# A change to a kernel

A Trainium2 kernel in raw Bass for eight cores. Each change is traced through the code before it is run; then its result is given, and at the end why.

## The inputs

From the reference program:

~~~python
D_MODEL = 2048
BATCH = 4
SEQ = 2048
DEPTH = 1
HEAD_DIM = 128
N_Q_HEADS = 8
N_KV_HEADS = 2
Q_PER_KV = N_Q_HEADS // N_KV_HEADS
ATTN_WIDTH = N_Q_HEADS * HEAD_DIM
KV_WIDTH = N_KV_HEADS * HEAD_DIM
FOURIER_GROUPS = 8
FOURIER_GROUP_DIM = 128
FOURIER_WIDTH = FOURIER_GROUPS * FOURIER_GROUP_DIM
MIX_WIDTH = ATTN_WIDTH + FOURIER_WIDTH
IN_WIDTH = ATTN_WIDTH + 2 * KV_WIDTH + FOURIER_WIDTH
Q_BLOCK = 128
GRID_W = 64
ROPE_THETA = 10000.0
ROPE_PAIRS = HEAD_DIM // 4
D_FF = 5632
CONV_WIDTH = 3
EPS = 1e-6
kernel_name = "hybrid_attn_fourier_convffn_encoder"
def setup_inputs(seed: int = 0) -> dict:
    key = jax.random.key(seed)
    ks = jax.random.split(key, 16)
    f32 = jnp.float32
    def nrm(k, shape, fan_in):
        return jax.random.normal(k, shape, f32) * (fan_in ** -0.5)
    def gain(k, shape):
        return 1.0 + 0.02 * jax.random.normal(k, shape, f32)
    return {
        "x": jax.random.normal(ks[0], (BATCH, SEQ, D_MODEL), f32),
        "norm1_g": gain(ks[1], (DEPTH, D_MODEL)),
        "w_in": nrm(ks[2], (DEPTH, D_MODEL, IN_WIDTH), D_MODEL),
        "q_norm_g": gain(ks[3], (DEPTH, HEAD_DIM)),
        "k_norm_g": gain(ks[4], (DEPTH, HEAD_DIM)),
        "w_fmix": nrm(ks[5], (DEPTH, FOURIER_GROUPS, FOURIER_GROUP_DIM, FOURIER_GROUP_DIM), FOURIER_GROUP_DIM),
        "attn_out_g": gain(ks[6], (DEPTH, ATTN_WIDTH)),
        "fourier_out_g": gain(ks[7], (DEPTH, FOURIER_WIDTH)),
        "w_out": nrm(ks[8], (DEPTH, MIX_WIDTH, D_MODEL), MIX_WIDTH),
        "norm2_g": gain(ks[9], (DEPTH, D_MODEL)),
        "w_up": nrm(ks[10], (DEPTH, D_MODEL, 2 * D_FF), D_MODEL),
        "conv_w": nrm(ks[11], (DEPTH, CONV_WIDTH, 2 * D_FF), CONV_WIDTH),
        "conv_b": 0.01 * jax.random.normal(ks[12], (DEPTH, 2 * D_FF), f32),
        "w_down": nrm(ks[13], (DEPTH, D_FF, D_MODEL), D_FF),
        "final_g": gain(ks[14], (D_MODEL,)),
    }
~~~

## The kernel

This version passes the check below. Parts that the changes do not touch are left out, as marked.

~~~python
import collections
from contextlib import ExitStack
import numpy as np
import ml_dtypes
import concourse.bass as bass
import concourse.mybir as mybir
from concourse.bass_utils import run_bass_kernel_spmd
F32 = mybir.dt.float32
BF16 = mybir.dt.bfloat16
F8 = mybir.dt.float8e4
AF = mybir.ActivationFunctionType
ALU = mybir.AluOpType
AX = mybir.AxisListType
D = 2048
S = 2048
T = 1024
NOWN = T + 2
NF = 257
UT = T + 4
HD = 128
NH = 8
# ... lines 22 to 28 stand in the diff
NST = 4
WK_AT = [0, 1, 2, 4, 6, 8, 10, 12, 14, 16]
WV_AT = [0, 2, 4, 8, 12, 16]
POSTS = [("k", t, 0) for t in range(8)] + [("q", t, 0) for t in range(9)]
for _t in range(8):
    POSTS += [("q", _t, 1), ("k", 8 + _t, 0)]
POSTS.append(("q", 8, 1))
ROPE_ROWS = [t if kind == "k" else (t if t < 8 else 16) for kind, t, _ in POSTS]
RING = [("post", p) for p in range(4, 17)] + [("f", t) for t in range(8)]
RING += [("post", p) for p in range(17, 34)] + [("fold", i) for i in range(16)]
RING_OF = {what: n for n, what in enumerate(RING)}
# ... lines 40 to 66 left out
    at = {p: [] for p in range(NPAIR + LAG)}
# ... lines 68 to 100 left out
FILL_AT, LATER_AT, FILL_USERS, FILL_USER = _fill_plan()
# ... lines 102 to 107 left out
FILL_FREED = []
# ... lines 109 to 122 left out
def fill_freed_dve(what):
    who, value = FILL_FREED[FILL_USER[what]]
# ... lines 125 to 132 left out
PW = [(0, 342), (342, 342), (684, 342)]
W0_TILES = [(4, (2,)), (5, (3,)), (6, (2,)), (0, (2, 3)), (1, (0,)), (2, (1,)), (3, (2,)), (7, (4, 5))]
W0_ADDS = {4: (1,), 5: (2,), 6: (3,), 0: (4, 5), 1: (6,), 2: (7,), 3: (8,), 7: (9, 10)}
N_W0 = 10
W_UNITS = [(dc, wi) for cbk, wi in ((1, 0), (1, 1), (1, 2), (2, 0), (3, 0), (2, 1), (3, 1), (2, 2), (3, 2))
# ... lines 138 to 140 left out
def _wout_plan():
    sums, squares, parts = [], [], []
    waiting, todo = [], []
    for m, (dc, wi) in enumerate(W_UNITS):
        now = []
        if len(waiting) > (1 if dc > 12 else 0):
            now.append(waiting.pop(0))
# ... lines 148 to 152 left out
        else:
            squares.append([])
            waiting.append((dc, wi))
        parts.append(todo[:3])
        del todo[:3]
    assert waiting == [(14, 2), (15, 2)] and not todo
    return sums, squares, parts
W_SUMS, W_SQUARES, W_PARTS = _wout_plan()
SQF_ORDER = [u for us in W_SQUARES for u in us]
SQF_AT = {u: i for i, u in enumerate(SQF_ORDER)}
SQF_RING = {}
for _u in SQF_ORDER:
    if _u[0]:
        SQF_RING[_u] = len(SQF_RING)
U2_VALUE = {(0, k): k + 1 for k in range(16)}
# ... lines 168 to 197 stand in the diff
    if col0 == 512:
        return [(0, 1, 0, 1), (1, 127, 511, -1)]
    return [(0, 128, 1024 - col0, -1)]
def z_first(t):
    return (128 * (t - 4), 1) if t >= 4 else (1 + 128 * (3 - t), 2)
class Mark:
    def __init__(self, sem):
        self.sem = sem
        self.n = 0
    def up(self):
        self.n += 1
        return self.n
def build_program():
    nc = bass.Bass("TRN2", target_bir_lowering=False)
    def dram(name, shape, dt=F32, kind="ExternalInput"):
        return nc.dram_tensor(name, list(shape), dt, kind=kind).ap()
# ... lines 214 to 234 left out
    wup_d = dram("wup", [128, 22 * 8192])
    wdn_d = dram("wdn", [128, 44 * 2048])
# ... lines 237 to 240 left out
    with es:
        arena = es.enter_context(nc.sbuf_tensor("arena", [128, ARENA_BYTES // 4], F32))
        psum = es.enter_context(nc.psum_tensor("psum", [128, 4096], F32))
        def sem(name):
            return es.enter_context(nc.semaphore(name))
        def at(off, nbytes, dtype=F32, shape=None, **dims):
            ap = arena[:, off // 4:(off + nbytes + 3) // 4]
            if dtype != F32:
                ap = ap.bitcast(dtype)
            return ap.rearrange(shape, **dims) if shape else ap
        def ps(bank, n=512, off=0):
            return psum[:, bank * 512 + off:bank * 512 + off + n]
# ... lines 253 to 256 left out
        R_SLOT, R_F, R_Q, R_MIX, R_A, R_C = 0, 49152, 81920, 114944, 147840, 207744
        slots = [at(R_SLOT + i * 16384, 16384, BF16) for i in range(3)]
        slots_kc = [s_.rearrange("p (k c) -> p k c", c=512) for s_ in slots]
        ident = at(R_C, 256, BF16)
        cw = at(R_C + 256, 1056)
        cb = at(R_C + 1312, 352)
# ... lines 263 to 314 left out
        wx = at(R_A, 16384, BF16)
        wx_kc = wx.rearrange("p (k c) -> p k c", c=512)
        hT = at(R_F, 16 * 4104, F32, "p (k t) -> p k t", t=1026)
        fcp = at(R_F + 6 * 4104, 4096)
        sqj = at(R_F + 6 * 4104 + 4096, 2048, BF16)
        acc = at(R_A + 44800, 4104)
        rT = at(R_A + 48904, 4104)
        sqf = [at(R_A + 53008 + i * 1376, 1376) for i in range(2)]
        sqb3 = [at(R_A + 55760 + i * 688, 688, BF16) for i in range(3)]
# ... lines 324 to 334 stand in the diff
        accd = at(R_A + 21504, 2048)
        accdb = at(R_A + 23552, 1024, BF16)
        rd = [at(R_A + 24576 + i * 2048, 2048) for i in range(3)]
        def post_src(p):
            kind, t, _ = POSTS[p]
# ... lines 340 to 345 left out
        def post_col(p):
            kind, t, _ = POSTS[p]
# ... lines 348 to 350 left out
        d_g1, d_gk, d_gq, d_id, d_small = (sem(n_) for n_ in ("d_g1", "d_gk", "d_gq", "d_id", "d_small"))
        d_stg = [sem(f"d_stg{i}") for i in range(4)]
        d_wk = [sem(f"d_wk{i}") for i in range(9)]
        d_wv = [sem(f"d_wv{i}") for i in range(5)]
        d_rope = [sem(f"d_rope{i}") for i in range(4)]
        d_win0, d_win1, d_win3, d_win4 = (sem(f"d_win{i}") for i in (0, 1, 3, 4))
# ... lines 357 to 372 stand in the diff
        s_zD, s_on, s_sqr, s_ssum, s_atm = (sem(n_) for n_ in ("s_zD", "s_on", "s_sqr", "s_ssum", "s_atm"))
        s_ems, s_fn, s_sqh, s_hss, s_hf = (sem(n_) for n_ in ("s_ems", "s_fn", "s_sqh", "s_hss", "s_hf"))
# ... lines 375 to 381 stand in the diff
            w3 = slots_kc[0]
            w2 = slots_kc[1]
            for k in range(16):
                e.wait_ge(s_xcv, k + 1)
                if k in WK_AT:
                    e.wait_ge(d_wk[WK_AT.index(k)], 16)
# ... lines 388 to 395 left out
                e.matmul(ps(7, 1, 8)[0:66, :], xsq[k % 4][:, T:T + 66], onec, start=False, stop=k == 15,
                         skip_group_check=True).then_inc(s_xst, 1)
# ... lines 398 to 403 left out
            for k in range(16):
                if k in WV_AT:
                    e.wait_ge(d_wv[WV_AT.index(k)], 16)
# ... lines 407 to 410 left out
            def ring_tile(n):
# ... lines 412 to 416 left out
                else:
                    before, j = RING[n - 5]
# ... lines 419 to 448 left out
            def tail(j):
                _, rows, heads = post_src(j)
# ... lines 451 to 667 left out
            def first_block(t):
                banks = dict(W0_TILES)[t]
                edge = t in (0, 7)
                c0, n = (1 + t * 128 if t else 0), (129 if edge else 128)
# ... lines 672 to 723 left out
            def norm_sum(dc, wi):
                c0, n = PW[wi]
                b = 6 + wi % 2
                q = 4 * wi + dc - 12
                if dc == 12:
                    e.wait_ge(s_accb, wi + 1)
                    e.matmul(ps(b, n), ones, accb[:, c0:c0 + n], start=True, stop=False)
                e.wait_ge(s_sqb, q + 1)
                e.matmul(ps(b, n), ones, sqb3[q % 3][:, 0:n], start=False, stop=dc == 15).then_inc(s_smm, 1)
            for m_, (dc, wi) in enumerate(W_UNITS):
                c0, n = PW[wi]
                if (dc, wi) == (4, 0):
                    e.wait_ge(d_wx, 16)
                elif (dc, wi) == (8, 0):
                    e.wait_ge(d_wo2, 16)
                elif (dc, wi) == (12, 0):
                    e.wait_ge(d_wo3, 16)
                e.wait_ge(s_wh, (6, 7, 8, 5)[m_] if m_ < 4 else N_W0 + m_ - 3)
                w = wx_kc if dc < 8 else slots_kc[0 if dc < 12 else 1]
                for fc in range(16):
                    m = e.matmul(ps(m_ % 4, n), w[:, fc, (dc % 4) * 128:(dc % 4 + 1) * 128], mixT[:, fc, c0:c0 + n],
                                 start=fc == 0, stop=fc == 15)
# ... lines 746 to 833 stand in the diff
            def last_sum(wv, j):
                if wv == 1:
                    e.wait_ge(s_fb, j + 1)
                    e.matmul(ps(5, 320), ones, sqb[j % 4][:, 0:320], start=j == 0, stop=j == 15).then_inc(s_fm, 1)
# ... lines 838 to 842 left out
            for dc in range(16):
                e.wait_ge(s_fh, 16 + dc - 5)
                last_mms(ps(FIN_RING[(16 + dc) % 6], 320), dc, 512, 320, 0, nch).then_inc(s_fd, 1)
# ... lines 846 to 865 left out
        def _(e):
# ... lines 867 to 896 left out
            def post(p):
                kind, t, _ = POSTS[p]
# ... lines 899 to 962 left out
            def out_norm(i):
# ... lines 964 to 966 left out
                e.activation(junkq, pout, AF.Square, accum_out=stat[:, c:c + 1], saturate=False,
                             scale=RT_1024).then_inc(s_astep, 1)
# ... lines 969 to 1002 left out
            def norm_root(wi):
                c0, n = PW[wi]
                e.wait_ge(s_smm, 4 * wi + 4)
                e.activation(rT[:, c0:c0 + n], ps(6 + wi % 2, n), AF.Ln, bias=epsc, scale=1.0 / D).then_inc(s_astep, 1)
                e.wait_ge(s_astep, step.up())
                e.activation(rT[:, c0:c0 + n], rT[:, c0:c0 + n], AF.Exp, scale=-0.5).then_inc(s_rT, 1)
            e.wait_ge(s_wh, N_W0)
            for m_, (dc, wi) in enumerate(W_UNITS):
# ... lines 1011 to 1013 left out
                for d_, w_ in W_SQUARES[m_]:
                    c0, n = PW[w_]
                    hv = hT[:, d_, c0:c0 + n]
                    if d_ == 0:
                        e.activation(acc[:, c0:c0 + n], hv, AF.Square)
                        continue
                    if d_ > 3:
                        e.wait_ge(s_wh, W_ADD[(d_, w_)])
# ... lines 1022 to 1024 left out
                    e.activation(sqf[i % 2][:, 0:n], hv, AF.Square).then_inc(s_sqf, 1)
                if dc >= 12:
                    c0, n = PW[wi]
                    q = 4 * wi + dc - 12
                    e.wait_ge(s_wh, W_ADD[(dc, wi)])
                    if q >= 3:
# ... lines 1031 to 1051 stand in the diff
                e.activation(rd[wv][:, 0:n], ps(bank, n), AF.Ln, bias=epsc, scale=1.0 / D).then_inc(s_astep, 1)
                e.wait_ge(s_astep, step.up())
                e.activation(rd[wv][:, 0:n], rd[wv][:, 0:n], AF.Exp, scale=-0.5).then_inc(s_rd, 1)
            for dc in range(16):
# ... lines 1056 to 1058 left out
                e.activation(accd if dc == 0 else sqd[dc % 3], hT[:, dc, 1:513], AF.Square).then_inc(s_fq, 1)
            for dc in range(16):
# ... lines 1061 to 1066 left out
                e.activation(sqb[dc % 4][:, 0:320], hT[:, dc, 513:833], AF.Square).then_inc(s_fb, 1)
# ... lines 1068 to 1081 left out
        def _(e):
# ... lines 1083 to 1109 left out
            def post(p):
                bank, rows, heads = post_src(p)
                n = heads * 128
                _, r = post_ss(p)
# ... lines 1114 to 1268 left out
            def first_add(t):
                banks = dict(W0_TILES)[t]
                edge = t in (0, 7)
                c0, n = (1 + t * 128 if t else 0), (129 if edge else 128)
                for i, value in enumerate(W0_ADDS[t]):
                    a, b = (2 * i, 2 * i + 2) if edge else (0, 4)
                    hv = hT[:, a:b, c0:c0 + n]
# ... lines 1276 to 1312 left out
            def norm_part(wi, k):
                c0, n = PW[wi]
                dst, src, r_ = u2T[:, k, c0:c0 + n], hT[:, k, c0:c0 + n], rT[:, c0:c0 + n]
                if wi == 1:
                    dst = u2T[:, k, c0:c0 + 346].rearrange("p (s c) -> p s c", c=173)[:, :, 0:171]
                    src, r_ = src.rearrange("p (s c) -> p s c", c=171), r_.rearrange("p (s c) -> p s c", c=171)
                elif wi == 2:
                    dst = u2T[:, k, c0 + 2:c0 + 2 + n]
# ... lines 1321 to 1325 left out
                if (wi, k) == (1, 15):
                    e.wait_ge(s_u2, U2_VALUE[(1, 15)])
                    for to, at_ in ((513, 515), (514, 512)):
                        e.tensor_scalar(u2T[:, :, to:to + 1], u2T[:, :, at_:at_ + 1], hm[:, 1:2], None,
                                        ALU.mult).then_inc(s_u2, 1)
            e.wait_ge(d_small, 80)
            for m_, (dc, wi) in enumerate(W_UNITS):
                c0, n = PW[wi]
                hv = hT[:, dc, c0:c0 + n]
                if dc == 12:
                    e.wait_ge(s_acc, SQF_RING[(11, wi)] + 1)
                    e.tensor_copy(accb[:, c0:c0 + n], acc[:, c0:c0 + n]).then_inc(s_accb, 1)
                e.wait_ge(s_wu, m_ + 1)
                if wi == 0:
                    e.wait_ge(d_hx[dc], 16)
                e.tensor_tensor(hv, ps(m_ % 4, n), hv, ALU.add).then_inc(s_wh, 1)
                for d_, w_ in W_SQUARES[m_]:
                    if d_ == 0:
                        continue
                    s0, n_ = PW[w_]
                    i = SQF_RING[(d_, w_)]
                    if i:
                        e.wait_ge(s_acc, i)
                    e.wait_ge(s_sqf, i + 1)
                    e.tensor_tensor(acc[:, s0:s0 + n_], acc[:, s0:s0 + n_], sqf[i % 2][:, 0:n_],
# ... lines 1351 to 1381 stand in the diff
                e.tensor_tensor(hv, ps(FIN_RING[m_ % 6], (dc1 - dc0) * n).rearrange("p (d t) -> p d t", t=n), hv,
                                ALU.add).then_inc(s_fh, 1)
            def square_sum(j):
# ... lines 1385 to 1387 left out
                e.tensor_tensor(accd if j < 15 else accdb, accd, sqd[j % 3], ALU.add).then_inc(s_fa, 1)
            def scale_out(dc, wv):
                t0, n = FIN_W[wv]
                hv = hT[:, dc, 1 + t0:1 + t0 + n]
# ... lines 1392 to 1395 left out
                e.scalar_tensor_tensor(hv, hv, gFT[:, dc:dc + 1], rd[wv][:, 0:n], ALU.mult, ALU.mult).then_inc(s_y, 1)
# ... lines 1397 to 1418 left out
        def _(e):
            def weights(dst, src, done):
                e.dma_start(out=dst, in_=src, max_dma_last_dim=8192).then_inc(done, 16)
# ... lines 1422 to 1430 left out
            def table(r):
# ... lines 1432 to 1436 left out
                e.tensor_tensor(ropet[r % 4], ropet[r % 4], gq_bc if POSTS[r][0] == "q" else gk_bc,
                                ALU.mult).then_inc(s_rpm, 1)
# ... lines 1439 to 1446 left out
            weights(slots[2], win_d[:, 8192:2 * 8192], d_win1)
# ... lines 1448 to 1450 left out
            weights(slots[2], win_d[:, 3 * 8192:4 * 8192], d_win3)
            e.dma_start(out=wfb, in_=wf_d).then_inc(d_wf, 16)
            e.wait_ge(s_tile, tile_value(("fold", 15)))
            weights(slots[2], wout_d[:, 0:8192], d_wo0)
            e.wait_ge(s_z, 32)
            weights(wx, wout_d[:, 8192:2 * 8192], d_wx)
# ... lines 1457 to 1483 stand in the diff
            for k in (0, 2):
                e.dma_start(out=stg[k], in_=xo_d[:, k * NOWN:(k + 1) * NOWN]).then_inc(d_stg[k], 16)
            for k in range(4, 16):
                e.wait_ge(s_sq, k - 3)
# ... lines 1488 to 1532 left out
            def result(dc0, dc1, wv):
                t0, n = FIN_W[wv]
# ... lines 1535 to 1555 left out
def _const_tables(half):
    own, mir, oth, halo = _token_order(half)
    slots = np.concatenate([mir, oth])
# ... lines 1559 to 1570 left out
    for par in range(2):
        i = 2 * kk + par
        ang = 2.0 * np.pi * ((jj[:, None] * i[None, :]) % S) / S
        sg = np.where((jj + par) % 2 == 1, 1.0 - 2.0 * half, 1.0)[:, None] * (1.0 - 2.0 * par)
# ... lines 1575 to 1588 left out
    return np.concatenate([cc, ns], axis=1).astype(ml_dtypes.bfloat16)
# ... lines 1590 to 1592 left out
def _tile_rows(w, ncols_blk):
# ... lines 1594 to 1596 left out
    a = w.reshape(nk, 128, nb, ncols_blk).transpose(1, 2, 0, 3)
    return np.ascontiguousarray(a).reshape(128, nb * nk * ncols_blk)
def prep_inputs(x, norm1_g, w_in, q_norm_g, k_norm_g, w_fmix, attn_out_g, fourier_out_g, w_out, norm2_g,
# ... lines 1600 to 1603 left out
    w_out0 = np.asarray(w_out, f32)[0]
    w_up0 = np.asarray(w_up, f32)[0]
    w_dn0 = np.asarray(w_down, f32)[0]
    conv_w0 = np.asarray(conv_w, f32)[0]
# ... lines 1608 to 1623 stand in the diff
    ccs = _channel_dft()
    ident = np.eye(128, dtype=f32).astype(ml_dtypes.bfloat16)
    tabs = [_const_tables(0), _const_tables(1)]
    common = {
        "ccs": ccs, "ident": ident,
        "g1T": np.ascontiguousarray(np.asarray(norm1_g, f32)[0].reshape(16, 128).T),
        "g2T": np.ascontiguousarray(np.asarray(norm2_g, f32)[0].reshape(16, 128).T),
        "gFT": np.ascontiguousarray(np.asarray(final_g, f32).reshape(16, 128).T),
        "gaT": np.ascontiguousarray(np.asarray(attn_out_g, f32)[0].reshape(8, 128).T), "gfT": np.ascontiguousarray(np.asarray(fourier_out_g, f32)[0].reshape(8, 128).T),
        "gq2": _with_swap(q_norm_g), "gk2": _with_swap(k_norm_g),
        "cb": cb_t, "wf": wf_t, "win": win_t, "wout": wout_t, "wup": wup_t, "wdn": wdn_t,
    }
    in_maps = []
    for c in range(8):
        b, half = c // 2, c % 2
# ... lines 1639 to 1654 left out
def kernel(**inputs):
# ... lines 1656 to 1661 left out
    for c in range(8):
        b, half = c // 2, c % 2
# ... lines 1664 to 1666 left out
~~~

## The check

Each version is built for the chip and then run in the instruction-level simulator with its race detector on. The run must end, and the outputs must be finite and agree with the reference within bounds. A version can fail by a data race, a semaphore race, a deadlock, NaN or inf, wrong values, a read of memory that it has not written, or a refusal by the build. The simulator fills memory that was never written with NaN and refuses most reads of bytes that still belong to an earlier tile.

## Change 1, to the kernel above

~~~diff
--- before.py
+++ after.py
@@ -22,7 +22,7 @@
 DFF = 5632
 NCH = DFF // 128
 EPS = 1e-6
-FFB = [(0, 12), (12, 12), (24, 12), (36, 8)]
+BLOCKS = [(0, 4), (4, 8), (12, 8), (20, 8), (28, 8), (36, 8)]
 SCALE = 1.0 / float(np.sqrt(HD))
 RT_HD = 1.0 / float(np.sqrt(HD))
 RT_1024 = 1.0 / float(np.sqrt(1024))
@@ -168,30 +168,46 @@
 U2_VALUE.update({(1, k): 17 + k for k in range(16)})
 U2_VALUE["edges"] = 34
 U2_VALUE.update({(2, k): 35 + k for k in range(16)})
-UD_LOADS = []
-UD_STEPS = []
-for _fb, (_c0, _n) in enumerate(FFB):
-    _first = _c0 // 2 + (1 if _fb else 0)
-    for _b in range(_first, (_c0 + _n) // 2):
-        UD_STEPS.append(("up", _b))
-    if _fb < 3:
-        UD_STEPS.append(("up", (_c0 + _n) // 2))
-    UD_STEPS.append(("down", _fb))
-for _kind, _i in UD_STEPS:
-    UD_LOADS += [("up", _i, 0)] if _kind == "up" else [("down", _i, q) for q in range(4 if _i < 3 else 2)]
-UD_AT = {w: r for r, w in enumerate(UD_LOADS)}
+PRODUCTS = ("m1", "m6", "m7", "m5", "m2", "m3", "m4")
+QUADS = ("11", "12", "21", "22")
+TAPS = [QUADS] + [("22", "11", "12", "21")] * (NCH - 1)
+def product_value(c, name):
+    return QUADS.index(name) + 1 if c == 0 else 4 + 7 * (c - 1) + PRODUCTS.index(name) + 1
+def tap_value(c, quad):
+    return 4 * c + TAPS[c].index(quad) + 1
+def conv_value(c, quad):
+    return 8 * c + 2 * TAPS[c].index(quad) + 2
+def sum_value(c, quad):
+    return 3 * (c - 1) + ("22", "12", "21").index(quad) + 1
+N_DOWN = 32 * (len(BLOCKS) - 1)
+DOWN_PLACES = (0, 2, 4, 5, 3)
+def _down_plan():
+    plan = {c: [] for c in range(NCH)}
+    n = 0
+    for b in range(1, len(BLOCKS)):
+        c0, size = BLOCKS[b]
+        counts = [4] * size if b < len(BLOCKS) - 1 else [5, 5, 5, 5, 5, 5, 2, 0]
+        for i, count in enumerate(counts):
+            for place in sorted(DOWN_PLACES[:count]):
+                plan[c0 + i].append((place, n))
+                n += 1
+    assert n == N_DOWN
+    return plan
+DOWN_PLAN = _down_plan()
+def down_at(c, place):
+    return [n for p, n in DOWN_PLAN[c] if p == place]
+def down_loads_at(c):
+    return [n // 4 + 1 for _, n in DOWN_PLAN[c] if n % 4 == 0 and 2 <= n // 4 + 1 < N_DOWN // 4]
+def down_col(load):
+    c0, n = BLOCKS[load // 8]
+    return c0 * 2048 + (load % 8) * n * 256
+def last_col(q):
+    return BLOCKS[-1][0] * 2048 + q * BLOCKS[-1][1] * 512
+def act_slot(c):
+    return c % 16
 FIN_W = ((0, 512), (512, 320), (832, 192))
 FIN_RING = (6, 7, 0, 1, 2, 3)
 Y_AFTER = (2, 2, 3, 3, 3, 3, 2, 0)
-def ud_slot(r):
-    return (2 + r) % 3
-def ud_value(r):
-    return 16 * (r // 3 + 1)
-def down_col(fb, q):
-    c0, n = FFB[fb]
-    return (c0 * 4 + q * n) * 512
-def act_slot(c):
-    return c % 16
 def own_map(col0):
     if col0 < 512:
         return [(0, 128, 512 + col0, 1)]
@@ -324,11 +340,28 @@
         accb = at(R_A + 57824, 2052, BF16)
         u2T = at(R_A, 32 * UT, BF16, "p (k t) -> p k t", t=UT)
         actT = at(R_MIX, 32768, BF16, "p (c t) -> p c t", t=1024)
-        tmps = [at(R_A + 32 * UT + i * 4112, 4112) for i in range(2)]
-        sg = at(R_A + 32 * UT + 8224, 4096)
-        tmp3 = [t_[:, 0:1026].rearrange("p (w c) -> p w c", c=342) for t_ in tmps]
-        tmp2 = [t_.rearrange("p (s c) -> p s c", c=514)[:, :, 0:512] for t_ in tmps]
-        sg2 = sg.rearrange("p (s c) -> p s c", c=512)
+        u_a = [[u2T[:, 8 * j:8 * j + 8, 514 * i:514 * i + 514] for j in range(2)] for i in range(2)]
+        t_a = [at(R_A + 32896 + i * 8224, 8224, BF16, "p (k t) -> p k t", t=514) for i in range(3)]
+        S1, S2, S4 = t_a
+        S3 = u_a[1][0]
+        up_w = [at(R_SLOT + 32768 + i * 8192, 8192, BF16, "p (q k c) -> p q k c", q=4, c=128) for i in range(2)]
+        T1, T2, T4 = (at(R_SLOT + i * 2048, 2048, BF16, "p (k c) -> p k c", c=128) for i in range(3))
+        down_w = [at(R_SLOT + 8192 + i * 4096, 4096, BF16, "p (j c) -> p j c", c=256) for i in range(2)]
+        last_w = [at(R_SLOT + off, 8192, BF16, "p (j c) -> p j c", c=512) for off in (8192, 32768, 40960, 0)]
+        gate, value = (at(R_SLOT + 16384 + i * 4096, 4096, F32, "p (h t) -> p h t", h=2) for i in range(2))
+        m1s = [at(R_SLOT + 24576 + i * 2064, 2064, F32, "p (s c) -> p s c", c=258) for i in range(2)]
+        u2s = at(R_SLOT + 28704, 2064, F32, "p (s c) -> p s c", c=258)
+        ws = at(R_A + 57568, 2064, F32, "p (s c) -> p s c", c=258)
+        def group(g):
+            return psum[:, 1024 * g:1024 * g + 1024].rearrange("p (s c) -> p s c", c=512)[:, :, 0:258]
+        def quad_src(c, quad):
+            if c == 0:
+                return group(QUADS.index(quad))
+            return {"11": group(0), "12": m1s[c % 2], "21": u2s, "22": ws}[quad]
+        def quad_dst(quad):
+            return (gate if quad[1] == "1" else value)[:, int(quad[0]) - 1].rearrange("p (s c) -> p s c", c=256)
+        def quad_channel(c, quad):
+            return c if quad[1] == "1" else NCH + c
         sqd = [at(R_A + i * 2048, 2048) for i in range(3)]
         sqb = [at(R_A + 6144 + i * 768, 768, BF16) for i in range(4)]
         hg = at(R_A + 9216, 12288, F32, "p (k t) -> p k t", t=192)
@@ -357,16 +390,18 @@
         d_wf, d_dft, d_ccs, d_rk, d_gain = (sem(n_) for n_ in ("d_wf", "d_dft", "d_ccs", "d_rk", "d_gain"))
         d_wo0, d_wx, d_wo2, d_wo3 = (sem(n_) for n_ in ("d_wo0", "d_wx", "d_wo2", "d_wo3"))
         d_hx = [sem(f"d_hx{i}") for i in range(16)]
-        d_ud = [sem(f"d_ud{i}") for i in range(3)]
+        d_up = [sem(f"d_up{i}") for i in range(2)]
+        d_dn = [sem(f"d_dn{i}") for i in range(2)]
+        d_last = [sem(f"d_last{i}") for i in range(4)]
         d_y = [sem(f"d_y{i}") for i in range(4)]
         s_xst, s_tile, s_trn, s_ab = (sem(n_) for n_ in ("s_xst", "s_tile", "s_trn", "s_ab"))
         s_s, s_pv, s_z, s_om = (sem(n_) for n_ in ("s_s", "s_pv", "s_z", "s_om"))
-        s_w0, s_wu, s_smm, s_up, s_dn = (sem(n_) for n_ in ("s_w0", "s_wu", "s_smm", "s_up", "s_dn"))
+        s_w0, s_wu, s_smm, s_m, s_dn = (sem(n_) for n_ in ("s_w0", "s_wu", "s_smm", "s_m", "s_dn"))
         s_fd, s_fs, s_fm = (sem(n_) for n_ in ("s_fd", "s_fs", "s_fm"))
         s_sq, s_r1, s_fev, s_r, s_tail = (sem(n_) for n_ in ("s_sq", "s_r1", "s_fev", "s_r", "s_tail"))
         s_foc, s_abe, s_exp, s_zA = (sem(n_) for n_ in ("s_foc", "s_abe", "s_exp", "s_zA"))
         s_afin, s_eroot, s_fnm, s_hroot = (sem(n_) for n_ in ("s_afin", "s_eroot", "s_fnm", "s_hroot"))
-        s_sqf, s_sqb, s_rT, s_ct, s_sg = (sem(n_) for n_ in ("s_sqf", "s_sqb", "s_rT", "s_ct", "s_sg"))
+        s_sqf, s_sqb, s_rT, s_m1, s_ct, s_sg = (sem(n_) for n_ in ("s_sqf", "s_sqb", "s_rT", "s_m1", "s_ct", "s_sg"))
         s_fq, s_fb, s_rd, s_astep = (sem(n_) for n_ in ("s_fq", "s_fb", "s_rd", "s_astep"))
         s_const, s_xcv, s_v1, s_fevD = (sem(n_) for n_ in ("s_const", "s_xcv", "s_v1", "s_fevD"))
         s_qn, s_rot, s_qr, s_fo, s_fold = (sem(n_) for n_ in ("s_qn", "s_rot", "s_qr", "s_fo", "s_fold"))
@@ -375,7 +410,8 @@
         s_wh, s_acc, s_accb, s_u2 = (sem(n_) for n_ in ("s_wh", "s_acc", "s_accb", "s_u2"))
         s_cv, s_act, s_dh, s_fh, s_fa, s_y, s_vstep = (sem(n_) for n_ in ("s_cv", "s_act", "s_dh", "s_fh", "s_fa",
                                                                          "s_y", "s_vstep"))
-        s_rpm = sem("s_rpm")
+        s_ts, s_u2s, s_ws, s_quad, s_tv = (sem(n_) for n_ in ("s_ts", "s_u2s", "s_ws", "s_quad", "s_tv"))
+        s_rpm, s_tp = sem("s_rpm"), sem("s_tp")
         block = es.enter_context(nc.Block())
         @block.tensor
         def _(e):
@@ -746,88 +782,113 @@
                 m.then_inc(s_wu, 1)
                 for unit in W_SUMS[m_]:
                     norm_sum(*unit)
-            def up_sweep(c, gv, wi):
-                c0 = 342 * wi
-                w = slots[ud_slot(UD_AT[("up", c // 2, 0)])].rearrange("p (k j c) -> p k j c", j=4, c=128)
+            def first_quad(quad, half):
+                i, j = int(quad[0]) - 1, int(quad[1]) - 1
+                c0 = 514 * i + 256 * half
                 for k in range(16):
-                    if c == 0:
-                        if (wi, gv) == (0, 0):
-                            if k == 9:
-                                norm_sum(14, 2)
-                                norm_sum(15, 2)
-                            if k == 0 or k > 8:
-                                e.wait_ge(s_u2, U2_VALUE[(1, max(k, 8))])
-                        elif (wi, gv, k) == (1, 0, 0):
-                            e.wait_ge(s_u2, U2_VALUE["edges"])
-                        elif (wi, gv) == (2, 0):
-                            e.wait_ge(s_u2, U2_VALUE[(2, k)])
-                    m = e.matmul(ps(3 * gv + wi, 344), w[:, k, 2 * (c % 2) + gv, :], u2T[:, k, c0:c0 + 344],
-                                 start=k == 0, stop=k == 15)
-                if wi == 2:
-                    m.then_inc(s_up, 1)
-            def up_block(b):
-                r = UD_AT[("up", b, 0)]
-                e.wait_ge(d_ud[ud_slot(r)], ud_value(r))
-                for c in (2 * b, 2 * b + 1):
-                    if c == 0:
-                        e.wait_ge(s_wh, N_W0 + len(W_UNITS) - 3)
-                        for wi in range(3):
-                            for gv in range(2):
-                                if (wi, gv) == (0, 1):
-                                    e.wait_ge(s_wh, N_W0 + len(W_UNITS))
-                                up_sweep(c, gv, wi)
-                        continue
-                    for gv in range(2):
-                        e.wait_ge(s_cv, 4 * (c - 1) + 2 * gv + 2)
-                        for wi in range(3):
-                            up_sweep(c, gv, wi)
-            def down_block(fb):
-                cbase, nch = FFB[fb]
-                e.wait_ge(s_act, cbase + nch)
-                for q in range(4):
-                    r = UD_AT[("down", fb, q)]
-                    w = slots[ud_slot(r)][:, 0:nch * 512].rearrange("p (j c) -> p j c", c=512)
-                    e.wait_ge(d_ud[ud_slot(r)], ud_value(r))
-                    for i in range(8):
-                        n = 32 * fb + 8 * q + i
-                        if n >= 2:
-                            e.wait_ge(s_dh, n - 1)
-                        t0 = 512 * (i % 2)
-                        for j in range(nch):
-                            m = e.matmul(ps(6 + n % 2), w[:, j, (i // 2) * 128:(i // 2 + 1) * 128],
-                                         actT[:, act_slot(cbase + j), t0:t0 + 512], start=j == 0, stop=j == nch - 1)
-                        m.then_inc(s_dn, 1)
-            for kind, i in UD_STEPS:
-                if kind == "up":
-                    up_block(i)
-                elif i < 3:
-                    down_block(i)
-            cbase, nch = FFB[3]
-            def last_w(dc):
-                r = UD_AT[("down", 3, dc // 8)]
-                w4 = slots[ud_slot(r)].rearrange("p (q j c) -> p q j c", q=2, c=512)
-                return w4[:, (dc // 4) % 2]
+                    if (quad, half) == ("11", 0):
+                        if k == 0:
+                            e.wait_ge(s_u2, U2_VALUE[(0, 15)])
+                        if k == 9:
+                            norm_sum(14, 2)
+                            norm_sum(15, 2)
+                    elif (quad, half) == ("21", 0):
+                        e.wait_ge(s_u2, U2_VALUE[(2, k)])
+                    m = e.matmul(group(QUADS.index(quad))[:, half, :], up_w[0][:, 2 * (k // 8) + j, k % 8, :],
+                                 u2T[:, k, c0:c0 + 258], start=k == 0, stop=k == 15)
+                if half == 1:
+                    m.then_inc(s_m, 1)
+            e.wait_ge(d_up[0], 16)
+            e.wait_ge(s_wh, N_W0 + len(W_UNITS))
+            first_quad("11", 0)
+            first_quad("12", 0)
+            e.wait_ge(s_u2, U2_VALUE["edges"])
+            first_quad("11", 1)
+            first_quad("12", 1)
+            first_quad("21", 0)
+            first_quad("22", 0)
+            first_quad("21", 1)
+            first_quad("22", 1)
+            def product(g, tokens, weights, first, last):
+                for k in range(8):
+                    for h in range(2):
+                        m = e.matmul(group(g)[:, h, :], weights[:, k, :], tokens[:, k, 256 * h:256 * h + 258],
+                                     start=first and k == 0, stop=last and k == 7, skip_group_check=True)
+                m.then_inc(s_m, 1)
+            def down_tile(n):
+                load = n // 4
+                cbase, nch = BLOCKS[n // 32]
+                if n % 4 == 0:
+                    e.wait_ge(d_dn[load % 2], 16 * (load // 2 + 1))
+                if n % 32 == 0:
+                    e.wait_ge(s_act, 2 * (cbase + nch))
+                if n >= 2:
+                    e.wait_ge(s_dh, n - 1)
+                w = down_w[load % 2]
+                c0, t0 = 128 * (n // 2 % 2), 512 * (n % 2)
+                for j in range(nch):
+                    m = e.matmul(ps(6 + n % 2), w[:, j, c0:c0 + 128], actT[:, act_slot(cbase + j), t0:t0 + 512],
+                                 start=j == 0, stop=j == nch - 1)
+                m.then_inc(s_dn, 1)
+            for c in range(1, NCH):
+                w = up_w[c % 2]
+                e.wait_ge(d_up[c % 2], 16 * (c // 2 + 1))
+                e.wait_ge(s_cv, conv_value(c - 1, "11"))
+                product(0, u_a[0][0], w[:, 0], True, False)
+                for n in down_at(c, 0):
+                    down_tile(n)
+                if c == 1:
+                    e.wait_ge(s_ts, 2)
+                    e.wait_ge(s_cv, conv_value(0, "12"))
+                else:
+                    e.wait_ge(s_quad, sum_value(c - 1, "12"))
+                e.wait_ge(s_tv, 2 * c)
+                product(1, S2, T2, True, False)
+                if c == 1:
+                    e.wait_ge(s_ts, 3)
+                    e.wait_ge(s_cv, conv_value(0, "21"))
+                else:
+                    e.wait_ge(s_quad, sum_value(c - 1, "21"))
+                e.wait_ge(s_tp, 2 * c - 1)
+                product(2, S3, w[:, 1], True, False)
+                for n in down_at(c, 2):
+                    down_tile(n)
+                e.wait_ge(s_u2s, c)
+                product(1, S1, T1, False, False)
+                for n in down_at(c, 3):
+                    down_tile(n)
+                e.wait_ge(s_m1, c)
+                product(0, u_a[0][1], w[:, 2], False, True)
+                for n in down_at(c, 4):
+                    down_tile(n)
+                if c == 1:
+                    e.wait_ge(s_ts, 4)
+                e.wait_ge(s_quad, sum_value(c, "22"))
+                product(1, S4, w[:, 3], False, True)
+                for n in down_at(c, 5):
+                    down_tile(n)
+                e.wait_ge(s_ws, c)
+                e.wait_ge(s_tp, 2 * c)
+                product(2, u_a[1][1], T4, False, True)
+            cbase, nch = BLOCKS[-1]
             def last_mms(out, dc, t0, n, j0, j1):
-                w3_ = last_w(dc)
                 for j in range(j0, j1):
-                    m = e.matmul(out, w3_[:, j, (dc % 4) * 128:(dc % 4 + 1) * 128],
+                    m = e.matmul(out, last_w[dc // 4][:, j, (dc % 4) * 128:(dc % 4 + 1) * 128],
                                  actT[:, act_slot(cbase + j), t0:t0 + n], start=j == 0, stop=j == nch - 1)
                 return m
-            r = UD_AT[("down", 3, 0)]
-            e.wait_ge(d_ud[ud_slot(r)], ud_value(r))
-            e.wait_ge(s_dh, 96)
-            e.wait_ge(s_act, NCH - 1)
+            e.wait_ge(d_last[0], 16)
+            e.wait_ge(s_dh, N_DOWN)
+            e.wait_ge(s_act, 2 * (NCH - 1))
             for dc in range(4):
                 if dc == 2:
-                    e.wait_ge(s_cv, 4 * (NCH - 1) + 2)
+                    e.wait_ge(s_cv, conv_value(NCH - 1, "11"))
                 last_mms(ps(FIN_RING[dc]), dc, 0, 512, 0, nch - 1)
-            e.wait_ge(s_act, NCH)
+            e.wait_ge(s_act, 2 * NCH)
             for dc in range(4):
                 last_mms(ps(FIN_RING[dc]), dc, 0, 512, nch - 1, nch).then_inc(s_fd, 1)
             for dc in range(4, 16):
-                if dc == 8:
-                    r = UD_AT[("down", 3, 1)]
-                    e.wait_ge(d_ud[ud_slot(r)], ud_value(r))
+                if dc % 4 == 0:
+                    e.wait_ge(d_last[dc // 4], 16)
                 if dc >= 6:
                     e.wait_ge(s_fh, dc - 5)
                 last_mms(ps(FIN_RING[dc % 6]), dc, 0, 512, 0, nch).then_inc(s_fd, 1)
@@ -1031,21 +1092,42 @@
                         e.wait_ge(s_smm, q - 2)
                     e.activation(sqb3[q % 3][:, 0:n], hT[:, dc, c0:c0 + n], AF.Square).then_inc(s_sqb, 1)
             norm_root(2)
+            def tap(c, quad):
+                ch = quad_channel(c, quad)
+                if c:
+                    e.wait_ge(s_act, 2 * (c - 1) + int(quad[0]))
+                e.activation(quad_dst(quad), quad_src(c, quad)[:, :, 1:257], AF.Identity, bias=cb[:, ch:ch + 1],
+                             scale=cw[:, 3 * ch + 1:3 * ch + 2]).then_inc(s_ct, 1)
+            def silu(c, quad):
+                e.wait_ge(s_cv, conv_value(c, quad))
+                e.activation(quad_dst(quad), quad_dst(quad), AF.Silu).then_inc(s_sg, 1)
             e.wait_ge(d_small, 80)
-            for c in range(NCH):
-                for gv in range(2):
-                    ch = gv * NCH + c
-                    e.wait_ge(s_up, 2 * c + gv + 1)
-                    if c:
-                        if gv:
-                            e.wait_ge(s_act, c)
-                        else:
-                            e.wait_ge(s_sg, c)
-                    pf3 = psum[:, 1536 * gv:1536 * gv + 1536].rearrange("p (w c) -> p w c", c=512)
-                    e.activation(tmp3[gv], pf3[:, :, 1:343], AF.Identity, bias=cb[:, ch:ch + 1],
-                                 scale=cw[:, 3 * ch + 1:3 * ch + 2]).then_inc(s_ct, 1)
-                e.wait_ge(s_cv, 4 * c + 2)
-                e.activation(sg2, tmp2[0], AF.Silu).then_inc(s_sg, 1)
+            for quad in QUADS:
+                e.wait_ge(s_m, product_value(0, quad))
+                tap(0, quad)
+            silu(0, "11")
+            silu(0, "21")
+            for c in range(1, NCH):
+                if c > 1:
+                    silu(c - 1, "11")
+                    e.wait_ge(s_quad, sum_value(c - 1, "21"))
+                    tap(c - 1, "21")
+                e.wait_ge(s_m, product_value(c, "m1"))
+                if c > 2:
+                    e.wait_ge(s_cv, conv_value(c - 2, "12"))
+                e.activation(m1s[c % 2], group(0), AF.Copy).then_inc(s_m1, 1)
+                if c > 1:
+                    silu(c - 1, "21")
+                e.wait_ge(s_quad, sum_value(c, "22"))
+                tap(c, "22")
+                e.wait_ge(s_m, product_value(c, "m2"))
+                tap(c, "11")
+                e.wait_ge(s_quad, sum_value(c, "12"))
+                tap(c, "12")
+            silu(NCH - 1, "11")
+            e.wait_ge(s_quad, sum_value(NCH - 1, "21"))
+            tap(NCH - 1, "21")
+            silu(NCH - 1, "21")
             e.activation(dmy[0:1, 1:2], onec[0:1], AF.Exp)
             def final_root(wv, bank):
                 n = FIN_W[wv][1]
@@ -1351,31 +1433,86 @@
                                     ALU.add).then_inc(s_acc, 1)
                 for part in W_PARTS[m_]:
                     norm_part(*part)
+            def weight_sums(c):
+                w = up_w[c % 2]
+                e.wait_ge(d_up[c % 2], 16 * (c // 2 + 1))
+                if c > 1:
+                    e.wait_ge(s_m, product_value(c - 1, "m5"))
+                e.tensor_tensor(T1, w[:, 1], w[:, 0], ALU.subtract).then_inc(s_tv, 1)
+                e.wait_ge(s_tv, 2 * c - 1)
+                if c > 1:
+                    e.wait_ge(s_tp, 2 * (c - 1))
+                e.tensor_tensor(T2, w[:, 3], T1, ALU.subtract).then_inc(s_tv, 1)
+            weight_sums(1)
             for k in range(16):
                 norm_part(2, k)
-            def conv(c):
-                for gv in range(2):
-                    ch = gv * NCH + c
-                    pf3 = psum[:, 1536 * gv:1536 * gv + 1536].rearrange("p (w c) -> p w c", c=512)
-                    e.wait_ge(s_ct, 2 * c + gv + 1)
-                    e.scalar_tensor_tensor(tmp3[gv], pf3[:, :, 0:342], cw[:, 3 * ch:3 * ch + 1], tmp3[gv], ALU.mult,
-                                           ALU.add).then_inc(s_cv, 1)
-                    e.wait_ge(s_cv, 4 * c + 2 * gv + 1)
-                    e.scalar_tensor_tensor(tmp3[gv], pf3[:, :, 2:344], cw[:, 3 * ch + 2:3 * ch + 3], tmp3[gv], ALU.mult,
-                                           ALU.add).then_inc(s_cv, 1)
-                e.wait_ge(s_cv, 4 * c + 4)
-                e.wait_ge(s_sg, c + 1)
-                e.tensor_tensor(actT[:, act_slot(c), :].rearrange("p (s c) -> p s c", c=512), tmp2[1], sg2,
+            def conv(c, quad):
+                ch = quad_channel(c, quad)
+                src, dst = quad_src(c, quad), quad_dst(quad)
+                e.wait_ge(s_ct, tap_value(c, quad))
+                e.scalar_tensor_tensor(dst, src[:, :, 0:256], cw[:, 3 * ch:3 * ch + 1], dst, ALU.mult,
+                                       ALU.add).then_inc(s_cv, 1)
+                e.wait_ge(s_cv, conv_value(c, quad) - 1)
+                e.scalar_tensor_tensor(dst, src[:, :, 2:258], cw[:, 3 * ch + 2:3 * ch + 3], dst, ALU.mult,
+                                       ALU.add).then_inc(s_cv, 1)
+            def gated(c, i):
+                e.wait_ge(s_cv, conv_value(c, f"{i + 1}2"))
+                e.wait_ge(s_sg, 2 * c + i + 1)
+                e.tensor_tensor(actT[:, act_slot(c), 512 * i:512 * i + 512], value[:, i], gate[:, i],
                                 ALU.mult).then_inc(s_act, 1)
-            for kind, i in UD_STEPS:
-                if kind == "up":
-                    conv(2 * i)
-                    conv(2 * i + 1)
-                elif i < 3:
-                    for n in range(32 * i, 32 * i + 32):
-                        hv = hT[:, (n // 2) % 16, 1 + 512 * (n % 2):513 + 512 * (n % 2)]
-                        e.wait_ge(s_dn, n + 1)
-                        e.tensor_tensor(hv, ps(6 + n % 2), hv, ALU.add).then_inc(s_dh, 1)
+            def down_adds(c, place):
+                for n in down_at(c, place):
+                    hv = hT[:, (n // 2) % 16, 1 + 512 * (n % 2):513 + 512 * (n % 2)]
+                    e.wait_ge(s_dn, n + 1)
+                    e.tensor_tensor(hv, ps(6 + n % 2), hv, ALU.add).then_inc(s_dh, 1)
+            e.wait_ge(s_u2, U2_VALUE[(2, 15)])
+            e.tensor_tensor(S1, u_a[1][0], u_a[1][1], ALU.add).then_inc(s_ts, 1)
+            e.wait_ge(s_ts, 1)
+            e.tensor_tensor(S2, S1, u_a[0][0], ALU.subtract).then_inc(s_ts, 1)
+            conv(0, "11")
+            conv(0, "12")
+            gated(0, 0)
+            e.wait_ge(s_m, product_value(0, "21"))
+            e.tensor_tensor(S3, u_a[0][0], u_a[1][0], ALU.subtract).then_inc(s_ts, 1)
+            conv(0, "21")
+            conv(0, "22")
+            e.tensor_tensor(S4, u_a[0][1], S2, ALU.subtract).then_inc(s_ts, 1)
+            for c in range(1, NCH):
+                if c > 1:
+                    e.wait_ge(s_m, product_value(c - 1, "m4"))
+                    e.tensor_tensor(u2s, group(2), u2s, ALU.add).then_inc(s_quad, 1)
+                    conv(c - 1, "12")
+                    gated(c - 1, 0)
+                    down_adds(c - 1, 5)
+                    conv(c - 1, "21")
+                down_adds(c, 0)
+                e.wait_ge(s_m, product_value(c, "m6"))
+                e.wait_ge(s_m1, c)
+                if c > 1:
+                    e.wait_ge(s_cv, conv_value(c - 1, "21"))
+                e.tensor_tensor(u2s, group(1), m1s[c % 2], ALU.add).then_inc(s_u2s, 1)
+                gated(c - 1, 1)
+                e.wait_ge(s_m, product_value(c, "m7"))
+                e.tensor_tensor(ws, group(2), m1s[c % 2], ALU.add).then_inc(s_ws, 1)
+                down_adds(c, 2)
+                e.wait_ge(s_m, product_value(c, "m5"))
+                e.wait_ge(s_ws, c)
+                e.tensor_tensor(ws, group(1), ws, ALU.add).then_inc(s_quad, 1)
+                down_adds(c, 3)
+                conv(c, "22")
+                conv(c, "11")
+                down_adds(c, 4)
+                e.wait_ge(s_m, product_value(c, "m3"))
+                e.tensor_tensor(m1s[c % 2], group(1), m1s[c % 2], ALU.add).then_inc(s_quad, 1)
+                if c + 1 < NCH:
+                    weight_sums(c + 1)
+            c = NCH - 1
+            e.wait_ge(s_m, product_value(c, "m4"))
+            e.tensor_tensor(u2s, group(2), u2s, ALU.add).then_inc(s_quad, 1)
+            conv(c, "12")
+            gated(c, 0)
+            conv(c, "21")
+            gated(c, 1)
             def last_add(m_, dc0, dc1, t0, n):
                 hv = hT[:, dc0:dc1, 1 + t0:1 + t0 + n]
                 e.wait_ge(s_fd, m_ + 1)
@@ -1457,27 +1594,52 @@
             e.wait_ge(s_om, 4)
             weights(slots[0], wout_d[:, 2 * 8192:3 * 8192], d_wo2)
             weights(slots[1], wout_d[:, 3 * 8192:4 * 8192], d_wo3)
-            for r, (kind, i, q) in enumerate(UD_LOADS):
-                dst = slots[ud_slot(r)]
-                if r == 0:
-                    e.wait_ge(s_w0, N_W0)
-                elif r == 1:
-                    e.wait_ge(s_wu, W_UNITS.index((11, 2)) + 1)
-                elif r == 2:
-                    e.wait_ge(s_wu, len(W_UNITS))
+            def up_load(c):
+                weights(up_w[c % 2].rearrange("p q k c -> p (q k c)"), wup_d[:, c * 4096:(c + 1) * 4096], d_up[c % 2])
+            def down_load(load):
+                n = BLOCKS[load // 8][1] * 256
+                weights(down_w[load % 2].rearrange("p j c -> p (j c)")[:, 0:n],
+                        wdn_d[:, down_col(load):down_col(load) + n], d_dn[load % 2])
+            def last_load(q):
+                weights(last_w[q].rearrange("p j c -> p (j c)"), wdn_d[:, last_col(q):last_col(q) + 4096], d_last[q])
+            def third_sum(c):
+                e.wait_ge(s_tv, 2 * c - 1)
+                e.tensor_tensor(up_w[c % 2][:, 1], up_w[c % 2][:, 3], up_w[c % 2][:, 1],
+                                ALU.subtract).then_inc(s_tp, 1)
+            def fourth_sum(c):
+                e.wait_ge(s_tv, 2 * c)
+                if c > 1:
+                    e.wait_ge(s_m, product_value(c - 1, "m4"))
+                e.tensor_tensor(T4, up_w[c % 2][:, 2], T2, ALU.subtract).then_inc(s_tp, 1)
+            e.wait_ge(s_w0, N_W0)
+            up_load(0)
+            up_load(1)
+            e.wait_ge(s_wu, W_UNITS.index((11, 2)) + 1)
+            down_load(0)
+            down_load(1)
+            third_sum(1)
+            fourth_sum(1)
+            e.wait_ge(s_m, product_value(0, "22"))
+            up_load(2)
+            for c in range(1, NCH):
+                for load in down_loads_at(c):
+                    e.wait_ge(s_dn, 4 * (load - 1))
+                    down_load(load)
+                if c + 1 < NCH:
+                    third_sum(c + 1)
+                if c + 2 == NCH:
+                    e.wait_ge(s_dn, N_DOWN)
+                    last_load(0)
+                e.wait_ge(s_m, product_value(c, "m3"))
+                e.wait_ge(s_tp, 2 * c)
+                if c + 2 < NCH:
+                    up_load(c + 2)
                 else:
-                    before, b, q_ = UD_LOADS[r - 3]
-                    if before == "up":
-                        e.wait_ge(s_up, 4 * b + 4)
-                    else:
-                        e.wait_ge(s_dn, 32 * b + 8 * q_ + 8)
-                if kind == "up":
-                    weights(dst, wup_d[:, i * 8192:(i + 1) * 8192], d_ud[ud_slot(r)])
-                elif i < 3:
-                    n = FFB[i][1] * 512
-                    weights(dst[:, 0:n], wdn_d[:, down_col(i, q):down_col(i, q) + n], d_ud[ud_slot(r)])
-                else:
-                    weights(dst, wdn_d[:, down_col(3, 2 * q):down_col(3, 2 * q) + 8192], d_ud[ud_slot(r)])
+                    last_load(c + 3 - NCH)
+                if c + 1 < NCH:
+                    fourth_sum(c + 1)
+            e.wait_ge(s_m, product_value(NCH - 1, "m4"))
+            last_load(3)
         @block.sync
         def _(e):
             e.dma_start(out=g1T, in_=g1_d).then_inc(d_g1, 16)
@@ -1608,16 +1770,15 @@
     conv_b0 = np.asarray(conv_b, f32)[0]
     win_t = _tile_rows(w_in0, 512)
     wout_t = _tile_rows(w_out0, 512)
-    g = w_up0[:, :DFF].reshape(16, 128, NCH, 128)
-    v = w_up0[:, DFF:].reshape(16, 128, NCH, 128)
-    gv = np.stack([g, v], axis=3)
-    gv = gv.reshape(16, 128, 22, 2, 2, 128)
-    wup_t = np.ascontiguousarray(gv.transpose(1, 2, 0, 3, 4, 5)).reshape(128, 22 * 8192)
+    g = w_up0[:, :DFF].reshape(2, 8, 128, NCH, 128)
+    v = w_up0[:, DFF:].reshape(2, 8, 128, NCH, 128)
+    gv = np.stack([g, v], axis=1)
+    wup_t = np.ascontiguousarray(gv.transpose(3, 4, 0, 1, 2, 5)).reshape(128, NCH * 4096)
     parts = []
-    wd = w_dn0.reshape(NCH, 128, 4, 512)
-    for (cbase, nch) in FFB:
-        for q in range(4):
-            parts.append(np.ascontiguousarray(wd[cbase:cbase + nch, :, q, :].transpose(1, 0, 2)).reshape(128, nch * 512))
+    for n, (cbase, nch) in enumerate(BLOCKS):
+        size = 512 if n == len(BLOCKS) - 1 else 256
+        wd = w_dn0[cbase * 128:(cbase + nch) * 128].reshape(nch, 128, D // size, size)
+        parts.append(np.ascontiguousarray(wd.transpose(1, 2, 0, 3)).reshape(128, nch * D))
     wdn_t = np.concatenate(parts, axis=1)
     wf_t = np.ascontiguousarray(np.asarray(w_fmix, f32)[0].transpose(1, 0, 2)).reshape(128, 1024)
     cb_t = np.ascontiguousarray(conv_b0.reshape(88, 128).T)
~~~

### Trace

1. Hunks in order.
 - `FFB` becomes `BLOCKS`: six blocks of 4, 8, 8, 8, 8, 8 chunks.
 - The `UD_*` tables give way to `product_value`, `tap_value`, `conv_value`, `sum_value` and `DOWN_PLAN`.
 - `tmps` and `sg` give way to `t_a`, `up_w`, `T1/T2/T4`, `down_w`, `last_w`, `gate`, `value`, `m1s`, `u2s`, `ws` and PSUM `group(g)`.
 - Semaphores `d_ud` and `s_up` go; `d_up`, `d_dn`, `d_last`, `s_m`, `s_m1`, `s_ts`, `s_u2s`, `s_ws`, `s_quad`, `s_tv`, `s_tp` arrive.
 - TensorE runs chunk 0 directly, then seven products per chunk with down tiles between them. ScalarE gets taps and SiLUs, VectorE the sums, convs and down adds, GpSimd the loads and two weight sums.
 - The host repacks `wup` and `wdn`.

2. Space. `t_a` covers R_A+32896 to 57568 (3 × 8224), and `ws` runs to 59632. R_A is 207744 − 147840 = 59904 bytes, so both fit. In the slots, `u2s` ends at 28704 + 2064 = 30768, below `up_w` at 32768. `down_w` ends at 16384, where `gate` begins. `S4` and `ws` cover old `sqb3` and `accb` bytes. TensorE's last reads of those precede `s_smm` 12, on which `norm_root(2)` waits before raising `s_rT`, and VectorE needs that `rT` for its last norm parts. Closed.

3. Algebra. With A the token halves and B the weights, `T4 = w[2] − T2` is the negative of the usual fourth sum, so m4 is added. Group 0 gives m1+m2. `ws` gives m1+m7+m6+m5. `m1s` gives m1+m6+m5+m3. `u2s` gives m1+m6+m7+m4. All four are the right quadrants. Each half of a group sits in its own bank (stride 512 fp32), so the two `start` flags clear different banks.

4. Chunk 0. "11" half 0 reads columns 0 to 257 after `s_u2` 16, which covers 0 to 341. Half 1 follows "edges". "21" waits 35+k. Group 3 is banks 6 and 7, and the bank-6 norm sum is read by `norm_root(2)` before (2,k) can arrive. That holds.

5. Does the in-place `S3` race with "22"? VectorE waits only `product_value(0, "21")` = 3, while "22" half 1 still reads `u2T[:, k, 770:1028]` for k < 8. However, `gated(0, 0)` comes earlier and waits `s_sg` 1. ScalarE issues `silu(0, "11")` after `tap(0, "22")`, whose wait is `s_m` 4. The value 4 is therefore already reached before `S3` is written, so the weaker wait does no harm.

6. `S4` reads `S2` with no `s_ts` 2 wait. Between them VectorE waits `s_cv` 1, raised by a conv issued after `S2`. PSUM's page of the Trainium skill calls VectorE's queue strict FIFO. The finish of that later instruction plausibly covers `S2`, but this is less explicit than the other waits. It remains a small doubt.

7. Weight buffers. `T1` is rewritten after m5(c−1), and `T2` after `s_tp` 2(c−1), so `fourth_sum` has read it. `third_sum` overwrites `w[1]` after `s_tv` 2c−1, when `T1` has read it. `up_load(c+2)` waits m3(c) and `s_tp` 2c, the last readers of that buffer. Closed.

8. Trip c = 1. TensorE m1 waits `s_cv` 2; m6 waits `s_ts` 2, `s_cv` 4, `s_tv` 2. VectorE then writes `u2s` and runs `gated(0, 1)`, taking `s_act` to 2; `tap(1, "22")` needs exactly 2. m7, m5, m2, m3 and m4 follow as their sums land. `DOWN_PLAN[1]` is empty, so no down tile interferes. Trips 2 and 3 go likewise: `gated(c-1, 0)` comes before m6(c), and `gated(c-1, 1)` after the `u2s` add.

9. Trip c = 4, the first with down tiles. `BLOCKS[1]` is (4, 8) with counts of 4, so the places are sorted (0, 2, 4, 5). `DOWN_PLAN[4]` is (0,0), (2,1), (4,2), (5,3). TensorE issues m1(4), then `for n in down_at(c, 0): down_tile(n)` with n = 0. There `n % 32 == 0` leads to `e.wait_ge(s_act, 2 * (cbase + nch))`, with `BLOCKS[0]` = (0, 4): `s_act` must reach 8.

10. Who raises `s_act` to 8? Chunks 0 to 3 give two increments each, so the eighth is `gated(3, 1)`. In the loop its only place is iteration c = 4, after
 `down_adds(c, 0)`, then `e.wait_ge(s_m, product_value(c, "m6"))`, then the `u2s` add. By then `gated(3, 0)` has brought `s_act` to 7.

11. VectorE in c = 4 runs the sum "21" of chunk 3, `conv(3, "12")`, `gated(3, 0)`, an empty `down_adds(3, 5)` and `conv(3, "21")`. It then enters `down_adds(4, 0)`, where n = 0 waits `s_dn` 1. Only `down_tile(0)` raises that, and TensorE holds it for `s_act` 8. Even without that add, VectorE would next wait for m6(4), which TensorE issues after the held tile. Both queues are in order, so neither can pass.

12. Can another increment break the cycle? `s_act` is raised only in `gated`, and `gated(3, 1)` is called only there; the calls after the loop are for chunk 43. `s_dn` is raised only by `down_tile`. ScalarE in c = 4 does `silu(3, "11")`, `tap(3, "21")`, the m1 copy and `silu(3, "21")`, then stops at `s_quad` for "22" of chunk 4. GpSimd cannot help either. The cycle closes on every schedule.

13. Remaining places, briefly. The counts sum to 4 × 32 + 32 = 160 = `N_DOWN`. Load L+1 waits `s_dn` 4L, so its buffer is free. Each VectorE add takes one PSUM input, and GpSimd's sums use SBUF only. The host packing matches `up_w[:, 2 * (k // 8) + j]`, and each 256-column `wdn` load starts at `down_col`.

14. Weighing. The step 6 doubt is minor and rests on completion order within one engine. The cycle of steps 9 to 11 is certain: TensorE waits for `s_act` 8 while VectorE waits for `s_dn` 1 ahead of the `gated(3, 1)` that would supply it. The expected outcome is a stop at chunk 4, before any output leaves.

Verdict before the run: it deadlocks (chance of passing: 3 in 100).

### Result

The version deadlocked.

~~~text
DeadlockException: Deadlock detected!
simulate(): machine quiescent with 5 timeline(s) still parked — deadlock:
  Core 0: DVE waits for PE, PE waits for DVE.
  Core 0: DVE is stuck at I-15400 (EventSemaphore, just before kernel.py:1467): s_dn (Sem180) is 0 and must be >= 1. PE I-5423 (Matmult, kernel.py:830) would add 1, but comes 4 instructions after I-5419, where PE is stuck; 159 more instructions would add to it.
  Core 0: PE is stuck at I-5419 (EventSemaphore, just before kernel.py:830): s_act (Sem231) is 7 and must be >= 8. DVE I-15408 (TensorTensor, kernel.py:1461) would add 1, but comes 8 instructions after I-15400, where DVE is stuck; 80 more instructions would add to it.
  Core 0: SP is stuck at I-18264 (EventSemaphore, just before kernel.py:1697): s_y (Sem235) is 0 and must be >= 2. DVE I-17440 (TensorScalarPtr, kernel.py:1533) would add 1, but comes 2040 instructions after I-15400, where DVE is stuck; 35 more instructions would add to it.
  Core 0: PL is stuck at I-17683 (EventSemaphore, just before kernel.py:1607): s_tv (Sem241) is 8 and must be >= 9. DVE I-15430 (TensorTensor, kernel.py:1441) would add 1, but comes 30 instructions after I-15400, where DVE is stuck; 77 more instructions would add to it.
  Core 0: ACT is stuck at I-13207 (EventSemaphore, just before kernel.py:1099): s_quad (Sem240) is 9 and must be >= 10. DVE I-15415 (TensorTensor, kernel.py:1500) would add 1, but comes 15 instructions after I-15400, where DVE is stuck; 119 more instructions would add to it.
~~~

## Trying a fix

Steps 9 to 11 found this: PE holds tile 0 for `s_act` 8 at value 7, while DVE waits for `s_dn` 1 ahead of `gated(3, 1)`. That call needs m6(4), so the tile must follow m6 and its add must follow `gated(c - 1, 1)`. Both move to place 1, for every chunk.

~~~diff
--- before.py
+++ after.py
@@ -181,5 +181,5 @@
     return 3 * (c - 1) + ("22", "12", "21").index(quad) + 1
 N_DOWN = 32 * (len(BLOCKS) - 1)
-DOWN_PLACES = (0, 2, 4, 5, 3)
+DOWN_PLACES = (1, 2, 4, 5, 3)
 def _down_plan():
     plan = {c: [] for c in range(NCH)}
@@ -836,6 +836,4 @@
                 e.wait_ge(s_cv, conv_value(c - 1, "11"))
                 product(0, u_a[0][0], w[:, 0], True, False)
-                for n in down_at(c, 0):
-                    down_tile(n)
                 if c == 1:
                     e.wait_ge(s_ts, 2)
@@ -845,4 +843,6 @@
                 e.wait_ge(s_tv, 2 * c)
                 product(1, S2, T2, True, False)
+                for n in down_at(c, 1):
+                    down_tile(n)
                 if c == 1:
                     e.wait_ge(s_ts, 3)
@@ -1486,5 +1486,4 @@
                     down_adds(c - 1, 5)
                     conv(c - 1, "21")
-                down_adds(c, 0)
                 e.wait_ge(s_m, product_value(c, "m6"))
                 e.wait_ge(s_m1, c)
@@ -1493,4 +1492,5 @@
                 e.tensor_tensor(u2s, group(1), m1s[c % 2], ALU.add).then_inc(s_u2s, 1)
                 gated(c - 1, 1)
+                down_adds(c, 1)
                 e.wait_ge(s_m, product_value(c, "m7"))
                 e.tensor_tensor(ws, group(2), m1s[c % 2], ALU.add).then_inc(s_ws, 1)
~~~

VectorE can now take m6(4), write `u2s` and raise `s_act` to 8 before it waits for tile 0. Tile numbers, the 160 total and the load waits stay the same; `s_dh` n − 1 still asks only for an add placed earlier. Tiles keep banks 6 and 7, apart from the product groups. The remaining risk is a fault after chunk 4 that the stop hid, such as a race or a value error. Chance of passing: 85 in 100.

The patched version passed the check.

The run confirms that the cycle is gone and that nothing it hid fails the check; the patched version was not run on a chip. The patch cures the fault. It gives up the down tile between m1 and m6 in all 39 chunks from 4 to 42, though only 4, 12, 20, 28 and 36 meet the `n % 32 == 0` wait there. A plan that moves just those five tiles, with the calls for both places kept, should do as well (not tried). Also, `gated(3, 1)` takes nothing from m6(4): it only stands behind VectorE's wait for it, so the tile did not have to follow m6. To put `gated(c - 1, 1)` ahead of `down_adds(c, 0)` is another way (not tried).

## Why change 1 failed

The deciding rule is that an in-order stream cannot reach an increment that lies behind the wait it is held at; here each engine waits for an increment that the other holds behind its own wait. The original kernel queued `conv` for a whole block, and one up block more, ahead of its down adds, which protected it. The Trainium skill's hang page lists unsatisfiable semaphore waits as a cause, so a chip should hang too (not run).

The trace in hindsight. The forecast was right, and by the real cause. Steps 9 to 11 decided it, and they hold. Step 12 also matches the parked engines: ACT waits `s_quad` 10, and `third_sum(5)` waits `s_tv` 9.

Step 6 left the `S4` read of `S2` open. The patched version keeps those lines and passed, which settles it for the checker, not for a chip. Steps 2 and 4 rest partly on the omitted lines of `norm_part`, where any `s_rT` wait would stand.

To carry over. When consumer tiles are interleaved into a producer loop, compare, at each block's first trip, the count its wait needs with the increments issued ahead of it on the supplying engine. Check that, before the last increment that the wait counts, the supplier does not wait for that tile or for anything that the consumer issues behind it, directly or through a third engine.
